# A change to a kernel

A Trainium2 kernel in raw Bass. Each change is traced through the code before it is run; then its result is given, and at the end why.

## The inputs

From the reference program:

~~~python
D_MODEL = 1024
BATCH = 1
SEQ = 512
DEPTH = 2
D_MIX = D_MODEL
W_CONV = D_MIX // 4
W_GLA = D_MIX // 4
W_MLA = D_MIX // 4
W_CFM = D_MIX // 4
SC_WIDTH = 3
GLA_HEADS = 4
GLA_DV = W_GLA // GLA_HEADS
GLA_DK = GLA_DV // 2
GLA_LOWRANK = 16
GLA_TAU = 16.0
GLA_CHUNK = 64
MLA_HEADS = 4
MLA_V_DIM = W_MLA // MLA_HEADS
MLA_NOPE = 64
MLA_ROPE = 32
MLA_Q_RANK = 256
MLA_KV_RANK = 128
ROPE_BASE = 10000.0
Q_BLOCK = 128
CFM_WIDTH = 31
D_FF = 2816
FFN_CONV_WIDTH = 3
DN_ALPHA = (2.0 * DEPTH) ** 0.25
DN_BETA = (8.0 * DEPTH) ** -0.25
EPS = 1e-5
SPLIT_SIZES = (
    W_CONV, W_CONV, W_CONV,
    GLA_HEADS * GLA_DK, GLA_HEADS * GLA_DK, W_GLA, W_GLA,
    GLA_LOWRANK, GLA_LOWRANK,
    MLA_Q_RANK, MLA_KV_RANK, MLA_ROPE,
    2 * W_CFM,
)
D_IN = sum(SPLIT_SIZES)
DEPTH_2 = 1
CTX_LEN = 256
GRID_W = 64
MIX_W = 2 * D_MODEL
SSD_HEADDIM = 64
SSD_W = 3 * MIX_W // 4
SSD_HEADS = SSD_W // SSD_HEADDIM
SSD_GROUPS = 4
SSD_HPG = SSD_HEADS // SSD_GROUPS
SSD_STATE = 128
def setup_inputs(seed=0):
    out = dict(first_inputs(seed))
    for name, value in second_inputs(seed + 1).items():
        if name != "x":
            out[name + "_2"] = value
    return out
def setup_inputs(seed=0):
    import zlib
    import numpy as np
    out = dict(_drawn_inputs(seed))
    spreads = {}
    factors = {'b_gla_a': 8.0,
     'g_gla_head': 6.704,
     'g_mla_q': 6.305,
     'g_mla_kv': 4.272,
     'g_cfm_ln': 5.17,
     'b_cfm_ln': 4.92,
     'g_branch': 3.417,
     'ctx_2': 7.158,
     'c_ctx_2': 8.0,
     'b_mod_2': 2.88,
     'norm1_w_2': 5.312,
     'norm2_w_2': 3.384,
     'conv_b_2': 21.996,
     'd_skip_2': 35.232,
     'ssd_norm_w_2': 6.205,
     'pool_scale_2': 2.799,
     'router_b_2': 6.975,
     'b1_2': 24.877,
     'b2_2': 64.0,
     'final_norm_w_2': 8.148}
    for name, (base, spread) in spreads.items():
        noise = np.random.default_rng([zlib.crc32(name.encode()), seed]).standard_normal(out[name].shape)
        drawn = base * np.exp(spread * noise) if base else spread * noise
        out[name] = jnp.asarray(drawn.astype(out[name].dtype))
    for name, factor in factors.items():
        out[name] = (out[name] * factor).astype(out[name].dtype)
    return out
~~~

## The kernel

This version passes the check below. Parts that the changes do not touch are left out, as marked.

~~~python
from contextlib import ExitStack
import numpy as np
import concourse.bass as bass
from concourse import mybir
P = 128
T = 512
TB = T // P
D = 1024
KD = D // P
DEPTH = 2
D_FF = 2816
KF = D_FF // P
# ... lines 13 to 34 left out
SSD_W = SSD_HEADS * HEAD_W
GW = HPG * HEAD_W
XC = SSD_W // P
SSD_TAPS = 5
DT_W = 2 * SSD_HEADS
EXPERTS = 32
TOP_K = 4
SPLITS = 6
# ... lines 43 to 50 left out
MAX_BLOCKS = T * TOP_K // P + EXPERTS
# ... lines 52 to 64 left out
AX = mybir.AxisListType.X
# ... lines 66 to 94 left out
    def up(self, *names):
        self.n += 1
        for name in names:
            self.note(*name)
        return 1
# ... lines 100 to 103 left out
def build(nc, io, marks, found):
    with ExitStack() as ctx:
        def sb(name, shape, dt=F32):
# ... lines 107 to 109 left out
        pe_done, act_done, dve_done = sem("pe_done"), sem("act_done"), sem("dve_done")
        moe_pe_done, moe_act_done, moe_dve_done = sem("moe_pe_done"), sem("moe_act_done"), sem("moe_dve_done")
        moe_pool_done = sem("moe_pool_done")
        pool_done = sem("pool_done")
        s_iota = sem("iota_loaded")
        s_bias = sem("expert_biases_loaded")
        s_zero = sem("token_rows_cleared")
        s_rows = sem("token_rows_stored")
        s_got = sem("block_rows_gathered")
# ... lines 119 to 128 left out
        s_used = sem("weight_tile_used")
        s_tile = [sem(f"weight_slot{r}_loaded") for r in range(RING)]
        bank_pairs = [ctx.enter_context(nc.psum_tensor(f"bank{i}", [P, 1024], F32)) for i in range(4)]
        banks = [bank_pairs[i // 2][:, i % 2 * 512:(i % 2 + 1) * 512] for i in range(8)]
# ... lines 133 to 140 left out
        xT = sb("xT", [P, KD, T])
        sq = sb("sq", [P, KD, T])
        rows_sb = sb("rows", [P, NROWS])
# ... lines 144 to 154 left out
        def const(name):
            a, n = CONST_AT[name]
            return consts[:, a:a + n]
# ... lines 158 to 167 left out
        def region(n):
            place[0] += n
            assert place[0] <= WORK, place
            return work[:, place[0] - n:place[0]]
        def rows(n, t=T):
            return region(n * t).rearrange("p (c t) -> p c t", t=t)
        def parts(name, n, t):
            region(n * t)
            return nc.alloc_sbuf_tensor_at(name, [P, n, t], F32R, offset=work_at + 4 * (place[0] - n * t))
# ... lines 177 to 249 left out
        xg_hi, xg_lo = parts("xg_hi", KD, P), parts("xg_lo", KD, P)
        act_hi, act_lo = parts("act_hi", KD, P), parts("act_lo", KD, P)
        pick = parts("pick", TB, P)
# ... lines 253 to 263 stand in the diff
        g_part, sig = region(D // 2), region(D // 2)
        u_part = rows(2, D // 2)
        biases_raw = work[:, raw_at:raw_at + 3 * D]
        two_idents = region(EXPERTS)
        slots = region(P)
        rank_e = region(TB)
        meta = region(4)
        gate_next, gate_cur = region(1), region(1)
        row_next, passed = region(1), region(4)
        idx_next, idx_cur = region(1).bitcast(I32), region(1).bitcast(I32)
        slot_row = region(TB)
        token_row = region(TB)
        iota = region(T)
        logits = rows(TB, EXPERTS + TOP_K)
        marked = rows(TB, EXPERTS + TOP_K)
        top8, sought = rows(TB, 8), rows(TB, 8)
# ... lines 280 to 286 stand in the diff
        def blocks_but_last(eng):
            return eng.value_load(table[0:1, 2, 0:1], min_val=EXPERTS - 1, max_val=MAX_BLOCKS - 1)
        def when(*name):
            return marks[name][1] if marks is not None else 1
        def reached(*name):
            return (sems[marks[name][0]], marks[name][1]) if marks is not None else (pe_done, 1)
        def in_turn(i, *name, more=True, back=0):
            key, count = marks[("moe" if more or back else "moe_last",) + name] if marks is not None else ("pe", 1)
            return i * per_turn(key) + (per_turn(key) * (1 - back) + count)
# ... lines 296 to 301 left out
        def bank_of(*name):
            return banks[marks[("bank",) + name][1] if marks is not None else 0]
        @block.sync
        def _(sp):
# ... lines 306 to 314 left out
            n_tiles = io["wstream"].shape[0]
# ... lines 316 to 318 left out
                sp.dma_start(ring[:, n % RING, :], io["wstream"][tile_at(n)]).then_inc(s_tile[n % RING], 16)
# ... lines 320 to 351 left out
        def _(pool):
            pool.wait_ge(dve_done, when("zeros"))
            pool.dma_start(y_rows.rearrange("(g p) d -> p g d", p=P),
                           padc[:].rearrange("p a t -> p (a t)")[:, 0:D].unsqueeze(1).to_broadcast(
                               [P, ROWS_X // P, D])).then_inc(s_put, 16)
            pool.wait_ge(pe_done, when("full", "down", DEPTH - 1, FFN_PARTS - 1, KD - 1))
            pool.dma_start(hc, io["ctx"].rearrange("p (k t) -> p k t", t=CTX)).then_inc(s_ctx, 16)
            pool.wait_ge(act_done, when("norm_out", ("ln2", DEPTH - 1), KD - 1))
            pool.dma_start(residual.rearrange("p (k t) -> p k t", t=T), hT[:]).then_inc(s_res, 16)
# ... lines 361 to 367 stand in the diff
                    pool.dma_start(biases_raw[half * 32:half * 32 + 32, at:at + n], io[name]).then_inc(s_bias, 16)
            did = Count("pool", found)
            nc.gpsimd.iota(slot_row, pattern=[[P, TB]], base=T, channel_multiplier=1,
                           allow_small_or_imprecise_dtypes=True).then_inc(pool_done, did.up())
            nc.gpsimd.iota(token_row, pattern=[[P, TB]], base=-T, channel_multiplier=1,
                           allow_small_or_imprecise_dtypes=True).then_inc(pool_done, did.up(("token_row",)))
            nc.gpsimd.memset(two_idents, 0.0).then_inc(pool_done, did.up())
            pool.wait_ge(pool_done, did.n)
            for half in range(2):
# ... lines 377 to 398 stand in the diff
                    pool.wait_ge(signal, count)
                nc.gpsimd.tensor_tensor(passed[:, n:n + 1], slot_row[:, 0:1], slot_row[:, 0:1], ALU.add).then_inc(
                    moe_pool_done, turn_did.up())
            def pick_slots(turn_did, mark, j, e):
                nc.gpsimd.tensor_copy(slots, iota[:, bass.ds(j * P, P)]).then_inc(mark, turn_did.up())
                nc.gpsimd.tensor_copy(rank_e.unsqueeze(2), rank[:, :, bass.ds(e, 1)]).then_inc(mark, turn_did.up())
                nc.gpsimd.tensor_copy(picks_e[:], picks[:, :, bass.ds(e, 1), :].bitcast(F32).rearrange(
                    "p b e c -> p b (e c)")).then_inc(mark, turn_did.up())
            def block_of(i, ahead):
# ... lines 408 to 419 stand in the diff
                nc.gpsimd.tensor_copy(gate_cur, gate_next).then_inc(moe_pool_done, turn_did.up(("gate_cur",)))
                nc.gpsimd.tensor_copy(idx_cur, idx_next).then_inc(moe_pool_done, turn_did.up())
                if more:
# ... lines 423 to 426 left out
                    nc.gpsimd.tensor_tensor(row_next, meta[:, 0:1], slot_row[:, bass.ds(j, 1)],
                        ALU.add).then_inc(moe_pool_done, turn_did.up())
                    pool.wait_ge(moe_pool_done, own_turn(i, turn_did))
                    nc.gpsimd.tensor_tensor(gate_next, meta[:, 1:2], meta[:, 2:3], ALU.add).then_inc(moe_pool_done,
# ... lines 431 to 452 left out
        def _(pe):
            did = Count("pe", found)
            state = {"job": 0, "tile": 0, "pending": 0, "stream": 0, "mod": 0}
            holder = [None] * 8
            def bank(*name):
                b = state["job"] % 8
                state["job"] += 1
                if holder[b] is not None:
                    pe.wait_ge(*reached("free", *holder[b]))
                holder[b] = name
                found[("bank",) + name] = ("bank", b)
                return banks[b]
            def mm(out, l, r, start, stop, *full):
                ins = nc.tensor.matmul(out, l, r, start=start, stop=stop)
                if full:
                    ins.then_inc(pe_done, did.up(("full",) + full))
                elif state["pending"]:
                    ins.then_inc(s_used, state["pending"])
                    state["pending"] = 0
            def loaded(index):
                n = state["tile"]
                state["tile"] += 1
                found[("tile", n)] = ("tile", index)
                pe.wait_ge(s_tile[n % RING], 16 * (n // RING + 1))
                return ring[:, n % RING, :]
            def tile():
                if state["stream"] == MOD_AT:
                    state["stream"] += 6 * KD
                state["stream"] += 1
                return loaded(state["stream"] - 1)
# ... lines 483 to 494 left out
            def used(n=1):
                state["pending"] += n
            def chunks(name, lhs, rhs, n, m=P, width=T, ready=None):
                out = bank(*name)
                for k in range(n):
                    if ready:
                        pe.wait_ge(*reached(*ready, k))
                    mm(out[0:m, 0:width], lhs(k), rhs(k), k == 0, k == n - 1, *(name if k == n - 1 else ()))
            def norm(tag, src, at, n, ones, center=True, width=T):
# ... lines 504 to 508 left out
                chunks(("var", tag), lambda k: ones, lambda k: squares(width)[:, at + k, :], n, width=width,
                       ready=("square", tag))
# ... lines 511 to 522 left out
            ident, ones, ones_mix, ones_d = const("ident"), const("ones"), const("ones_mix"), const("ones_d")
# ... lines 524 to 662 left out
                def up(t, c, v):
                    hi, lo = split_tile(t)
                    pe.wait_ge(dve_done, when("w_lo", l, t))
                    out = bank("up", l, c, v)
                    for k in range(KD):
                        three(out, hi, lo, h_hi, h_lo, k, k, k == 0, k == KD - 1,
                              *(("up", l, c, v) if k == KD - 1 else ()))
                    did.note("split_used", l, t)
                    used()
# ... lines 672 to 700 left out
            def turn(c):
                for kind, n, src in (("x", TB, conv_x[:, c % 2] if c < XC else b_t[:, c - XC]),
# ... lines 703 to 705 left out
                    for b in range(n):
                        ins = nc.tensor.transpose(out[:, b * P:(b + 1) * P], src[:, b * P:(b + 1) * P], ident)
# ... lines 708 to 730 left out
            def gate_projection(cg, b):
# ... lines 732 to 737 left out
                if b == TB - 1:
                    used(4)
            pool_projection(0)
            pe.wait_ge(dve_done, when("la"))
            out = bank("cs")
            for b in range(NB):
                for d, tri in enumerate((const("upto"), const("from"))):
                    a = b * DT_W + d * SSD_HEADS
                    mm(out[:, a:a + SSD_HEADS], tri, la[:, b, d * SSD_HEADS:(d + 1) * SSD_HEADS], True, True,
# ... lines 747 to 752 stand in the diff
                    pool_projection(POOL_BEFORE[s])
                if kind == "x":
                    c_of = lambda g: c_t[:, g, b * P:(b + 1) * P]
                    out = bank("cb", s)
                    for g in range(GROUPS):
                        mm(out[:, g * P:(g + 1) * P], b_t[:, g, b * P:(b + 1) * P], c_of(g), True, True,
# ... lines 759 to 796 left out
            state["stream"] = after_conv + z_tiles + 5
            for b in range(TB):
                pe.wait_ge(dve_done, when("ynormed", b))
            for c in range(XC):
                out = bank("yt", c)
                for b in range(TB):
                    ins = nc.tensor.transpose(out[:, b * P:(b + 1) * P], ytok[:, b, c * P:(c + 1) * P], ident)
                ins.then_inc(pe_done, did.up(("full", "yt", c)))
            for m in range(KD):
                out = bank("out2", m)
                for k in range(XC + 4):
# ... lines 808 to 811 left out
                    mm(out[:], w[:, k % 8, :], mixed[:, k, :], k == 0, k == XC + 3,
                       *(("out2", m) if k == XC + 3 else ()))
                    if k % 8 == 7:
                        used()
                if m > 0:
# ... lines 817 to 830 stand in the diff
                    for k in range(4):
                        ins = nc.tensor.transpose(out[:, k * P:(k + 1) * P],
                                                  xT[:, half * 4 + k, b * P:(b + 1) * P], ident)
                    ins.then_inc(pe_done, did.up(("full", "h2t", b, half)))
            pe.wait_ge(dve_done, when("chosen"))
            out = bank("rank")
            for b in range(TB + 1):
# ... lines 838 to 853 stand in the diff
                                           stop=b == TB - 1)
                return ins
            def x_turned(half):
                out = banks[(6, 0)[half]]
                for k in range(4):
# ... lines 859 to 869 stand in the diff
            pe.wait_ge(pool_done, when("second_pick"))
            def expert_block(i, more):
                turn_did = Count("pe", found, ("moe" if more else "moe_last",))
                def bias(out, at):
                    for n in range(2):
                        ins = nc.tensor.matmul(out[n][:], sel, biases[:, at + n * 512:at + (n + 1) * 512], start=True,
                                               stop=False)
                    return ins
                def product(t, left_hi, left_lo, out, k):
                    pe.wait_ge(s_lo, i * MOE_TILES + (t + 1))
                    hi, lo = w_hi[t % SPLITS], w_lo[t % SPLITS]
                    for p, (l, r) in enumerate(((left_hi, hi), (left_hi, lo), (left_lo, hi))):
                        for n in range(2):
                            ins = nc.tensor.matmul(out[n][:], l[:, k, :], r[:, n * 512:(n + 1) * 512], start=False,
                                                   stop=(k, p) == (KD - 1, 2))
                    ins.then_inc(s_freed, 1)
                def act_turned(half):
                    pe.wait_ge(moe_dve_done, in_turn(i, "act", half, more=more))
                    for k in range(4):
                        ins = nc.tensor.transpose(banks[6 + half][:, k * P:(k + 1) * P],
# ... lines 890 to 900 left out
                for k in range(KD):
                    product(KD + k, xg_hi, xg_lo, banks[2:4], k)
# ... lines 903 to 905 left out
                bias(banks[4:6], 2 * D).then_inc(moe_pe_done, turn_did.up(("y_bias",)))
                pe.wait_ge(moe_dve_done, in_turn(i, "act_lo", 0, more=more))
                for k in range(3):
                    product(2 * KD + k, act_hi, act_lo, banks[4:6], k)
                if more:
# ... lines 911 to 917 stand in the diff
                    x_turned(1).then_inc(moe_pe_done, turn_did.up(("x_t", 1)))
                pe.wait_ge(moe_dve_done, in_turn(i, "act_lo", 1, more=more))
                for k in range(4, KD):
                    product(2 * KD + k, act_hi, act_lo, banks[4:6], k)
# ... lines 922 to 929 left out
            for m in range(KD):
                out = bank("sums", m)
                for b in range(TB):
                    ins = nc.tensor.transpose(out[:, b * P:(b + 1) * P], h2[:, b, m * P:(m + 1) * P], ident)
# ... lines 934 to 936 left out
        def _(act):
# ... lines 938 to 1283 left out
            nc.scalar.activation(rs_tok[:], sumsq[:], ACT.Sqrt, bias=const("eps2"),
                scale=1.0 / SSD_W).then_inc(act_done, did.up(("tok_dev",)))
            for g in range(4):
                act.wait_ge(pe_done, when("full", "poolw", g))
                act.wait_ge(act_done, did.n)
                nc.scalar.activation(mixed[:, XC + g, :], bank_of("poolw", g)[:], ACT.Copy, scale=col2("pool_scale",
                    g)).then_inc(act_done, did.up(("free", "poolw", g), ("mixed", XC + g)))
            for c in range(XC):
                act.wait_ge(pe_done, when("full", "yt", c))
# ... lines 1293 to 1298 stand in the diff
                    ("x2",), k)))
# ... lines 1300 to 1316 stand in the diff
                act.wait_ge(s_tile[t % RING], i * (16 * MOE_TILES // RING) + 16 * (n_tiles // RING + t // RING + 1))
                if t >= SPLITS:
                    act.wait_ge(s_freed, i * MOE_TILES + (t + 1 - SPLITS))
                nc.scalar.activation(w_hi[t % SPLITS], ring[:, t % RING, :], ACT.Copy).then_inc(s_hi, 1)
            act.wait_ge(pe_done, when("full", "h2t", TB - 1, 1))
            act.wait_ge(dve_done, when("normed_all", ("x2",)))
# ... lines 1323 to 1334 stand in the diff
                def sigmoid(half):
                    act.wait_ge(moe_dve_done, in_turn(i, "g_part", half, more=more))
                    nc.scalar.activation(sig, g_part, ACT.Sigmoid, scale=SWIGLU_ALPHA).then_inc(moe_act_done,
                        turn_did.up(("sig", half)))
                def round_act(half):
                    act.wait_ge(moe_pe_done, in_turn(i, "act_t", half, more=more))
                    nc.scalar.activation(act_hi[:, 4 * half:4 * half + 4, :], by_slot(6 + half),
                        ACT.Copy).then_inc(moe_act_done, turn_did.up(("act_hi", half)))
                for t in range(SPLITS, KD + SPLITS):
# ... lines 1344 to 1383 left out
        def _(dve):
# ... lines 1385 to 1520 left out
                    nc.vector.tensor_copy(qc[0:NOPE, h, :], src[0:NOPE, :]).then_inc(dve_done, did.up(("free", "qh",
                        l, h)))
# ... lines 1523 to 1785 left out
            nc.vector.tensor_tensor(wdec[:], wdec[:], dt[:], ALU.mult).then_inc(dve_done, did.up(("free", "total")))
# ... lines 1787 to 1868 left out
                        nc.vector.tensor_copy(st, src).then_inc(dve_done, did.up(("free", "st", s, g), ("state", s)))
                    else:
                        dve.wait_ge(dve_done, did.n)
                        nc.vector.tensor_tensor(st, st, src, ALU.add).then_inc(dve_done, did.up(("free", "st", s, g),
                            ("state", s)))
# ... lines 1874 to 1915 left out
            nc.vector.reciprocal(rs_tok[:], rs_tok[:]).then_inc(dve_done, did.up())
            for b in range(TB):
# ... lines 1918 to 1926 stand in the diff
                    0:1], in1=hT[:, m, :], op0=ALU.mult, op1=ALU.add).then_inc(dve_done, did.up(("free", "out2", m),
                    ("mixer_out", m)))
            rms_scaled(("x2",), xT, hT, lambda k: gains[:, 2, k:k + 1])
            dve.wait_ge(pe_done, when("full", "out2", KD - 1))
# ... lines 1931 to 1944 stand in the diff
                dve.wait_ge(dve_done, did.n)
                nc.vector.tensor_copy(sought[:, b, 0:TOP_K], top8[:, b, 0:TOP_K]).then_inc(dve_done, did.up())
                dve.wait_ge(dve_done, did.n)
                nc.vector.tensor_scalar(gate[:, b, :], logits[:, b, 0:EXPERTS], top8[:, b, 0:1], None,
                    ALU.subtract).then_inc(dve_done, did.up(("logits_less_max",)))
                dve.wait_ge(dve_done, did.n)
                nc.vector.match_replace(marked[:, b, :], sought[:, b, :], logits[:, b, :], PICKED).then_inc(dve_done,
                    did.up())
# ... lines 1953 to 1961 stand in the diff
            dve.wait_ge(dve_done, did.n)
            nc.vector.tensor_reduce(gate_sum, gate, AX, ALU.add).then_inc(dve_done, did.up())
# ... lines 1964 to 1966 left out
            nc.vector.tensor_tensor(gate, gate, gate_sum.unsqueeze(2).to_broadcast([P, TB, EXPERTS]),
                ALU.mult).then_inc(dve_done, did.up())
            dve.wait_ge(pe_done, when("full", "rank"))
            src = bank_of("rank")
            dve.wait_ge(dve_done, did.n)
            nc.vector.scalar_tensor_tensor(out=rank, in0=src[:, 0:TB * EXPERTS].rearrange("p (b e) -> p b e",
                e=EXPERTS), scalar=1.0, in1=chosen, op0=ALU.add, op1=ALU.mult).then_inc(dve_done, did.up())
# ... lines 1974 to 1979 stand in the diff
                in1=token_row.unsqueeze(2).to_broadcast([P, TB, EXPERTS]), op0=ALU.mult, op1=ALU.add).then_inc(dve_done,
                did.up())
            nc.vector.tensor_copy(picks[:, :, :, 1], gate).then_inc(dve_done, did.up())
            dve.wait_ge(dve_done, did.n)
# ... lines 1984 to 2031 stand in the diff
                nc.vector.memset(above[:, 0:1], 0.0).then_inc(primed, per_turn(key))
                dve.wait_ge(primed, per_turn(key))
            nc.vector.tensor_copy(table[r], table_f[r]).then_inc(dve_done, did.up(("table",)))
            dve.wait_ge(dve_done, did.n)
            by_slot = lambda b: banks[b].rearrange("p (k s) -> p k s", s=P)
            def rest_of_tile(i, t):
# ... lines 2038 to 2052 stand in the diff
                    pairs = bank_pairs[half][:].rearrange("p (n two) -> p n two", two=2)
                    u = u_part[:, half, :]
                    dve.wait_ge(s_freed, i * MOE_TILES + (half + 1) * KD)
# ... lines 2056 to 2110 left out
def _mod_parts():
# ... lines 2112 to 2121 left out
    assert first == 6 * KD, first
_mod_parts()
SCAN = [(0, "c", 0), (1, "c", 1), (0, "c", 1), (1, "c", 0)]
for _b in range(TB):
# ... lines 2126 to 2131 stand in the diff
    out, left = [], TWO_PI
    for bits in (10, 11, 24):
        e = np.floor(np.log2(left))
        unit = 2.0 ** (e + 1 - bits)
        part = np.floor(left / unit) * unit if bits < 24 else float(np.float32(left))
        out.append(float(part))
# ... lines 2138 to 2149 left out
    full = -(-k // 8) * 8
# ... lines 2151 to 2155 left out
def layer_tiles(inp, l):
# ... lines 2157 to 2165 left out
    pick = lambda n: cut[n] if n in cut else cut[n[:-1]][:, int(n[-1]) * P:(int(n[-1]) + 1) * P]
# ... lines 2167 to 2173 left out
    up = np.zeros((P, 512), w.dtype)
# ... lines 2175 to 2198 left out
def block2_tiles(inp):
# ... lines 2200 to 2204 left out
    router = np.concatenate([inp["router_w_2"][0], np.zeros((D, P - EXPERTS), w.dtype)], 1)
    return [_tiles(inp["w_mod_2"][0]), _tiles(dtw), _tiles(xbc), z, _tiles(pool), pw[None], _tiles(inp["w_out_2"][0]), _tiles(router)]
def layout(inputs):
# ... lines 2208 to 2218 left out
    rows = [inp["dt_bias_2"], inp["a_log_2"], inp["d_skip_2"], inp["router_b_2"]]
# ... lines 2220 to 2222 left out
    return {"x": np.ascontiguousarray(inp["x"][0].T.reshape(KD, P, T).transpose(1, 0, 2).reshape(P, KD * T)),
            "positions": inp["positions"], "cols": np.concatenate(cols, 1), "consts": constants(),
            "wstream": np.concatenate(tiles, 0), "iota": np.tile(np.arange(T, dtype=np.float32), (P, 1)),
# ... lines 2226 to 2229 left out
def kernel(**inputs):
# ... lines 2231 to 2233 left out
    def program(marks):
        nc = _bacc.Bacc("TRN2", target_bir_lowering=False, num_devices=1)
        io = {n: nc.dram_tensor(f"in_{n}", a.shape, mybir.dt.from_np(a.dtype), kind="ExternalInput").ap()
              for n, a in arrays.items()}
        io["out"] = nc.dram_tensor("out_h", (P, KD * T), F32, kind="ExternalOutput").ap()
# ... lines 2239 to 2245 left out
~~~

## The check

Each version is built for the chip and then run in the instruction-level simulator with its race detector on. The run must end, and the outputs must be finite and agree with the reference within bounds. A version can fail by a data race, a semaphore race, a deadlock, NaN or inf, wrong values, a read of memory that it has not written, or a refusal by the build. The simulator fills memory that was never written with NaN and refuses most reads of bytes that still belong to an earlier tile.

## Change 1, to the kernel above

~~~diff
--- before.py
+++ after.py
@@ -253,11 +253,13 @@
         sel = parts("sel", 1, P)[:, 0, :]
         picks = parts("picks", TB * EXPERTS, 4)[:].rearrange("p (b e) c -> p b e c", e=EXPERTS)
         picks_e = parts("picks_e", TB, 4)
-        biases = parts("biases", 1, 3 * D)[:, 0, :]
         w_parts = [nc.alloc_sbuf_tensor_at(f"w_part{i}", [P, TILE], F32R, offset=x_at + 4 * i * TILE)[:] for i in range(8)]
         w_parts += [parts(f"w_part{8 + i}", 1, TILE)[:, 0, :] for i in range(2 * SPLITS - 8)]
         w_hi, w_lo = w_parts[0::2], w_parts[1::2]
+        biases = parts("biases", 1, 3 * D)[:, 0, :]
         h2 = rows(TB, D)
+        pick_first = act_lo[:, 0:TB, :]
+        picks_e_first = act_lo[:, TB, 0:4 * TB].rearrange("p (b c) -> p b c", c=4)
         raw_at = place[0]
         block_rows = region(D)
         y_slot = region(D)
@@ -280,7 +282,9 @@
         chosen, gate, rank = rows(TB, EXPERTS), rows(TB, EXPERTS), rows(TB, EXPERTS)
         gate_sum = region(TB)
         n_blk, blk_end, above = region(EXPERTS), region(EXPERTS), region(EXPERTS)
-        of_block = rows(MAX_BLOCKS + 1, EXPERTS)
+        of_block = region(EXPERTS)
+        tab = region(2)
+        logits_t = u_part[0:EXPERTS, 0, :]
         table_f = rows(4, MAX_BLOCKS + 1)
         table = rows(4, MAX_BLOCKS + 1).bitcast(I32)
         block = ctx.enter_context(nc.Block())
@@ -361,7 +365,7 @@
             pool.wait_ge(s_res, 16)
             pool.wait_ge(dve_done, when("gated", Z_BESIDE - 1))
             pool.dma_start(hT[:], residual.rearrange("p (k t) -> p k t", t=T)).then_inc(s_res, 16)
-            pool.wait_ge(pe_done, when("full", "out2", KD - 1))
+            pool.wait_ge(pe_done, when("full", "yt", XC - 1))
             pool.dma_start(iota, io["iota"]).then_inc(s_iota, 16)
             for half in range(2):
                 for at, name, n in ((0, "b1", 2 * D), (2 * D, "b2", D)):
@@ -377,22 +381,12 @@
                 r = slice(half * 32, half * 32 + 32)
                 nc.gpsimd.tensor_copy(two_idents[r, :], const("ident")[r, r]).then_inc(pool_done, did.up())
             pool.wait_ge(pool_done, did.n)
+            pool.wait_ge(pe_done, when("full", "out2", KD - 1))
             nc.gpsimd.tensor_copy(sel, two_idents[:, 0:1].to_broadcast([P, P])).then_inc(pool_done,
                 did.up(("first_sel",)))
             def gather():
                 nc.gpsimd.indirect_dma_start(out=block_rows, out_offset=None, in_=x_rows[:, :],
                     in_offset=bass.IndirectOffsetOnAxis(ap=idx_next, axis=0)).then_inc(s_got, 16)
-            pool.wait_ge(act_done, when("first_meta_kept"))
-            nc.gpsimd.tensor_tensor(row_next, meta[:, 0:1], slot_row[:, 0:1], ALU.add).then_inc(pool_done, did.up())
-            nc.gpsimd.tensor_tensor(gate_next, meta[:, 1:2], meta[:, 2:3], ALU.add).then_inc(pool_done, did.up())
-            pool.wait_ge(pool_done, did.n)
-            nc.gpsimd.tensor_copy(idx_next, row_next).then_inc(pool_done, did.up())
-            pool.wait_ge(pool_done, did.n)
-            pool.wait_ge(s_zero, 16)
-            pool.wait_ge(s_rows, 16)
-            pool.wait_ge(dve_done, when("biases"))
-            gather()
-            pool.wait_ge(pe_done, when("first_x_t"))
             pool.wait_ge(dve_done, when("table"))
             def after(turn_did, n, *waits):
                 for signal, count in waits:
@@ -408,12 +402,21 @@
                 e = pool.value_load(table[0:1, 0, bass.ds(i + ahead, 1)], min_val=0, max_val=EXPERTS - 1)
                 return e, pool.value_load(table[0:1, 1, bass.ds(i + ahead, 1)], min_val=0, max_val=TB - 1)
             e, j = block_of(0, 1)
-            pool.wait_ge(pe_done, when("first_meta"))
+            pool.wait_ge(dve_done, when("picks_e"))
             pick_slots(did, pool_done, j, e)
             pool.wait_ge(pool_done, did.n)
             for b in range(TB):
                 nc.gpsimd.tensor_scalar(pick[:, b, :], slots, rank_e[:, b:b + 1], None,
                     ALU.is_equal).then_inc(pool_done, did.up(("second_pick",)))
+            pool.wait_ge(act_done, when("first_meta_kept"))
+            nc.gpsimd.tensor_tensor(row_next, meta[:, 0:1], slot_row[:, 0:1], ALU.add).then_inc(pool_done, did.up())
+            nc.gpsimd.tensor_tensor(gate_next, meta[:, 1:2], meta[:, 2:3], ALU.add).then_inc(pool_done, did.up())
+            pool.wait_ge(pool_done, did.n)
+            nc.gpsimd.tensor_copy(idx_next, row_next).then_inc(pool_done, did.up())
+            pool.wait_ge(pool_done, did.n)
+            pool.wait_ge(s_zero, 16)
+            pool.wait_ge(s_rows, 16)
+            pool.wait_ge(dve_done, when("biases"))
             def route(i, more):
                 turn_did = Count("pool", found, ("moe" if more else "moe_last",))
                 after(turn_did, 0, (moe_pool_done, own_turn(i, turn_did)), (s_put, i * 16 + 16))
@@ -747,6 +750,9 @@
                        *(("cs",) if (b, d) == (NB - 1, 1) else ()))
             mm(bank("total")[:, 0:NB * DT_W], ones, la.rearrange("p b n -> p (b n)"), True, True, "total")
             pool_projection(1)
+            for i in range(PAD_TILES):
+                loaded(io["wstream"].shape[0] - PAD_TILES + i)
+                used()
             pe.wait_ge(act_done, when("conv_out", "x", XC + 2 * GROUPS - 1))
             for s, (d, kind, b) in enumerate(SCAN):
                 if kind == "c" and s in POOL_BEFORE:
@@ -817,14 +823,14 @@
                     running("var", ("x2",), sq, m - 1, ("square", ("x2",)))
             running("var", ("x2",), sq, KD - 1, ("square", ("x2",)))
             w = tile().rearrange("p (k m) -> p k m", m=P)
-            out = bank("router")
+            chunks(("router",), lambda k: w[:, k, 0:EXPERTS], lambda k: xT[:, k, :], KD, EXPERTS,
+                   ready=("norm_out", ("x2",)))
+            used()
+            pe.wait_ge(dve_done, when("logits_t"))
+            out = bank("logits")
             for b in range(TB):
-                for k in range(KD):
-                    if b == 0:
-                        pe.wait_ge(act_done, when("norm_out", ("x2",), k))
-                    mm(out[:, b * EXPERTS:(b + 1) * EXPERTS], xT[:, k, b * P:(b + 1) * P], w[:, k, 0:EXPERTS],
-                       k == 0, k == KD - 1, *(("router",) if (b, k) == (TB - 1, KD - 1) else ()))
-            used()
+                mm(out[:, b * EXPERTS:(b + 1) * EXPERTS], logits_t[:, b * P:(b + 1) * P], ident[0:EXPERTS, 0:EXPERTS],
+                   True, True, *(("logits",) if b == TB - 1 else ()))
             for b in range(TB):
                 for half in range(2):
                     out = bank("h2t", b, half)
@@ -838,16 +844,12 @@
                 for c in range(min(b + 1, TB)):
                     mm(out[:, b * EXPERTS:(b + 1) * EXPERTS], const("before") if c == b else ones, chosen[:, c, :],
                        c == 0, c == min(b, TB - 1), *(("rank",) if (b, c) == (TB, TB - 1) else ()))
-            n_tiles = io["wstream"].shape[0]
-            while state["stream"] < n_tiles:
-                tile()
-                used()
+            assert state["stream"] == io["wstream"].shape[0] - PAD_TILES
             for b in range(8):
                 if holder[b] is not None:
                     pe.wait_ge(*reached("free", *holder[b]))
                     holder[b] = None
-            nc.tensor.matmul(banks[0][:, 0:2], ident, ident[:, 0:2], start=True, stop=True)\
-              .then_inc(s_used, state["pending"])
+            assert state["pending"] == 0
             def meta_of_slots():
                 for b in range(TB):
                     ins = nc.tensor.matmul(banks[7][:, 0:4], pick[:, b, :], picks_e[:, b, :], start=b == 0,
@@ -859,11 +861,27 @@
                     ins = nc.tensor.transpose(out[:, k * P:(k + 1) * P],
                                               block_rows[:, (half * 4 + k) * P:(half * 4 + k + 1) * P], ident)
                 return ins
+            def first_x_of_slots(half):
+                out = banks[(6, 0)[half]]
+                for k in range(4):
+                    c = half * 4 + k
+                    for b in range(TB):
+                        ins = nc.tensor.matmul(out[:, k * P:(k + 1) * P], h2[:, b, c * P:(c + 1) * P],
+                                               pick_first[:, b, :].bitcast(F32), start=b == 0, stop=b == TB - 1)
+                ins.then_inc(pe_done, did.up(("first_x_t", half)))
             pe.wait_ge(dve_done, when("first_pick"))
-            meta_of_slots().then_inc(pe_done, did.up(("first_meta",)))
-            pe.wait_ge(s_got, 16)
-            x_turned(0)
-            x_turned(1).then_inc(pe_done, did.up(("first_x_t",)))
+            pe.wait_ge(act_done, when("h2_row", TB - 1, 1))
+            first_x_of_slots(0)
+            pe.wait_ge(dve_done, when("block_table"))
+            for i in range(2):
+                ins = nc.tensor.matmul(banks[5][0:1, i * P:(i + 1) * P], tab[:, i:i + 1], ident, start=True, stop=True)
+            ins.then_inc(pe_done, did.up(("table_turned",)))
+            first_x_of_slots(1)
+            pe.wait_ge(dve_done, when("picks_e"))
+            for b in range(TB):
+                ins = nc.tensor.matmul(banks[7][:, 0:4], pick_first[:, b, :], picks_e_first[:, b, :], start=b == 0,
+                                       stop=b == TB - 1)
+            ins.then_inc(pe_done, did.up(("first_meta",)))
             pe.wait_ge(dve_done, when("table"))
             pe.wait_ge(dve_done, when("first_xg_kept"))
             pe.wait_ge(dve_done, when("biases"))
@@ -911,7 +929,7 @@
                     pe.wait_ge(moe_act_done, in_turn(i, "meta_kept", more=more))
                 act_turned(1)
                 if more:
-                    pe.wait_ge(s_got, i * 16 + 32)
+                    pe.wait_ge(s_got, i * 16 + 16)
                     x_turned(0).then_inc(moe_pe_done, turn_did.up(("x_t", 0)))
                 product(2 * KD + 3, act_hi, act_lo, banks[4:6], 3)
                 if more:
@@ -1293,6 +1311,9 @@
                 act.wait_ge(act_done, did.n)
                 nc.scalar.activation(mixed[:, c, :], bank_of("yt", c)[:], ACT.Copy, scale=col2("ssd_norm_w",
                     c)).then_inc(act_done, did.up(("free", "yt", c), ("mixed", c)))
+            act.wait_ge(s_bias, 64)
+            act.wait_ge(dve_done, when("biases_cleared"))
+            nc.scalar.activation(biases[0:64, :], biases_raw[0:64, :], ACT.Copy).then_inc(act_done, did.up(("biases_hi",)))
             for k in range(KD):
                 act.wait_ge(dve_done, when("mixer_out", k))
                 nc.scalar.activation(sq[:, k, :], hT[:, k, :], ACT.Square).then_inc(act_done, did.up(("square",
@@ -1300,17 +1321,15 @@
             deviation(("x2",), "eps2")
             shifted(("x2",), xT, xT, KD, lambda k: modv[:, 3 * KD + k, 0:1])
             for b in range(TB):
+                if b == TB // 2:
+                    act.wait_ge(dve_done, when("logits_less_max"))
+                    act.wait_ge(act_done, did.n)
+                    nc.scalar.activation(gate, gate, ACT.Exp).then_inc(act_done, did.up(("gate_exp",)))
                 for half in range(2):
                     act.wait_ge(pe_done, when("full", "h2t", b, half))
                     act.wait_ge(act_done, did.n)
                     nc.scalar.activation(h2[:, b, half * 512:(half + 1) * 512], bank_of("h2t", b, half),
                         ACT.Copy).then_inc(act_done, did.up(("h2_row", b, half), ("free", "h2t", b, half)))
-            act.wait_ge(s_bias, 64)
-            act.wait_ge(dve_done, when("biases_cleared"))
-            nc.scalar.activation(biases[0:64, :], biases_raw[0:64, :], ACT.Copy).then_inc(act_done, did.up(("biases_hi",)))
-            act.wait_ge(dve_done, when("logits_less_max"))
-            act.wait_ge(act_done, did.n)
-            nc.scalar.activation(gate, gate, ACT.Exp).then_inc(act_done, did.up(("gate_exp",)))
             n_tiles = io["wstream"].shape[0]
             by_slot = lambda b: banks[b].rearrange("p (k s) -> p k s", s=P)
             def round_tile(i, t):
@@ -1323,12 +1342,12 @@
             for t in range(SPLITS):
                 act.wait_ge(s_tile[t % RING], 16 * (n_tiles // RING + t // RING + 1))
                 nc.scalar.activation(w_hi[t % SPLITS], ring[:, t % RING, :], ACT.Copy).then_inc(s_hi, 1)
+            for half in range(2):
+                act.wait_ge(pe_done, when("first_x_t", half))
+                nc.scalar.activation(xg_hi[:, 4 * half:4 * half + 4, :], by_slot((6, 0)[half]),
+                    ACT.Copy).then_inc(act_done, did.up(("first_xg_hi", half)))
             act.wait_ge(pe_done, when("first_meta"))
             nc.scalar.activation(meta, banks[7][:, 0:4], ACT.Copy).then_inc(act_done, did.up(("first_meta_kept",)))
-            act.wait_ge(pe_done, when("first_x_t"))
-            for half in range(2):
-                nc.scalar.activation(xg_hi[:, 4 * half:4 * half + 4, :], by_slot((6, 0)[half]),
-                    ACT.Copy).then_inc(act_done, did.up(("first_xg_hi", half)))
             act.wait_ge(dve_done, when("table"))
             def expert_block(i, more):
                 turn_did = Count("act", found, ("moe" if more else "moe_last",))
@@ -1918,9 +1937,15 @@
                 dve.wait_ge(dve_done, did.n)
                 nc.vector.tensor_scalar(ytok[:, b, :], ytok[:, b, :], rs_tok[:, b:b + 1], None,
                     ALU.mult).then_inc(dve_done, did.up(("ynormed", b)))
+            dve.wait_ge(pe_done, when("full", "yt", XC - 1))
+            nc.vector.memset(biases.bitcast(F32), 0.0).then_inc(dve_done, did.up(("biases_cleared",)))
             for m in range(KD):
                 if m == 0:
                     dve.wait_ge(s_res, 32)
+                if m == 1:
+                    dve.wait_ge(act_done, when("biases_hi"))
+                    nc.vector.tensor_tensor(biases[32:64, :], biases_raw[32:64, :], biases[32:64, :].bitcast(F32),
+                        ALU.subtract).then_inc(dve_done, did.up(("biases",)))
                 dve.wait_ge(pe_done, when("full", "out2", m))
                 dve.wait_ge(dve_done, did.n)
                 nc.vector.scalar_tensor_tensor(out=hT[:, m, :], in0=bank_of("out2", m)[:], scalar=modv[:, 2 * KD + m,
@@ -1931,14 +1956,16 @@
             dve.wait_ge(dve_done, did.n)
             nc.vector.memset(logits[:, :, EXPERTS:], NO_LOGIT).then_inc(dve_done, did.up())
             nc.vector.memset(sought[:, :, TOP_K:], NO_LOGIT).then_inc(dve_done, did.up())
-            nc.vector.memset(biases.bitcast(F32), 0.0).then_inc(dve_done, did.up(("biases_cleared",)))
             nc.vector.memset(picks[:, :, :, 3:4].bitcast(F32), 0.0).then_inc(dve_done, did.up())
             dve.wait_ge(pe_done, when("full", "router"))
-            dve.wait_ge(dve_done, did.n)
-            nc.vector.tensor_tensor(logits[:, :, 0:EXPERTS], bank_of("router")[:,
+            nc.vector.tensor_copy(logits_t, bank_of("router")[0:EXPERTS, :]).then_inc(dve_done, did.up(("logits_t",),
+                ("free", "router")))
+            dve.wait_ge(pe_done, when("full", "logits"))
+            dve.wait_ge(dve_done, did.n)
+            nc.vector.tensor_tensor(logits[:, :, 0:EXPERTS], bank_of("logits")[:,
                 0:TB * EXPERTS].rearrange("p (b e) -> p b e", e=EXPERTS),
                 row("router_b").unsqueeze(1).to_broadcast([P, TB, EXPERTS]), ALU.add).then_inc(dve_done,
-                did.up(("free", "router")))
+                did.up(("free", "logits")))
             for b in range(TB):
                 dve.wait_ge(dve_done, did.n)
                 nc.vector.max(top8[:, b, :], logits[:, b, 0:EXPERTS]).then_inc(dve_done, did.up())
@@ -1953,9 +1980,6 @@
             dve.wait_ge(dve_done, did.n)
             nc.vector.tensor_scalar(chosen, marked[:, :, 0:EXPERTS], PICKED, None, ALU.is_equal).then_inc(dve_done,
                 did.up(("chosen",)))
-            dve.wait_ge(act_done, when("biases_hi"))
-            nc.vector.tensor_tensor(biases[32:64, :], biases_raw[32:64, :], biases[32:64, :].bitcast(F32),
-                ALU.subtract).then_inc(dve_done, did.up(("biases",)))
             dve.wait_ge(act_done, when("gate_exp"))
             dve.wait_ge(dve_done, did.n)
             nc.vector.tensor_tensor(gate, gate, chosen, ALU.mult).then_inc(dve_done, did.up())
@@ -1974,6 +1998,42 @@
             dve.wait_ge(dve_done, did.n)
             nc.vector.tensor_scalar(rank, rank, -1.0, None, ALU.add).then_inc(dve_done, did.up())
             dve.wait_ge(s_iota, 16)
+            dve.wait_ge(dve_done, did.n)
+            for b in range(TB):
+                nc.vector.tensor_scalar(pick_first[:, b, :], iota[:, 0:P], rank[:, b, 0:1], None,
+                    ALU.is_equal).then_inc(dve_done, did.up(("first_pick",)))
+            count = src[:, TB * EXPERTS:(TB + 1) * EXPERTS]
+            dve.wait_ge(dve_done, did.n)
+            nc.vector.memset(n_blk, 1.0).then_inc(dve_done, did.up())
+            for j in range(1, TB):
+                dve.wait_ge(dve_done, did.n)
+                nc.vector.tensor_scalar(above, count, j * P + 0.5, None, ALU.is_gt).then_inc(dve_done,
+                    did.up(("free", "rank")))
+                dve.wait_ge(dve_done, did.n)
+                nc.vector.tensor_tensor(n_blk, n_blk, above, ALU.add).then_inc(dve_done, did.up())
+            dve.wait_ge(dve_done, did.n)
+            one = const("ones")[:, 0:1]
+            dve.wait_ge(pool_done, when("token_row"))
+            nc.vector.tensor_tensor_scan(blk_end, one.to_broadcast([P, EXPERTS]), n_blk, float(T), ALU.mult,
+                ALU.add).then_inc(dve_done, did.up())
+            r = slice(0, 1)
+            dve.wait_ge(dve_done, did.n)
+            nc.vector.tensor_scalar(of_block, blk_end, slot_row[:, 0:1], None, ALU.is_le).then_inc(dve_done, did.up())
+            dve.wait_ge(dve_done, did.n)
+            nc.vector.tensor_reduce(tab[:, 0:1], of_block, AX, ALU.add).then_inc(dve_done, did.up())
+            dve.wait_ge(dve_done, did.n)
+            nc.vector.tensor_tensor(of_block, of_block, n_blk, ALU.mult).then_inc(dve_done, did.up())
+            dve.wait_ge(dve_done, did.n)
+            nc.vector.tensor_reduce(tab[:, 1:2], of_block, AX, ALU.add).then_inc(dve_done, did.up())
+            dve.wait_ge(dve_done, did.n)
+            nc.vector.tensor_tensor(tab[:, 1:2], slot_row[:, 0:1], tab[:, 1:2], ALU.subtract).then_inc(dve_done, did.up())
+            nc.vector.tensor_scalar(tab[:, 0:1], tab[:, 0:1], EXPERTS - 1.0, None, ALU.min).then_inc(dve_done, did.up())
+            dve.wait_ge(dve_done, did.n)
+            nc.vector.tensor_scalar(tab[:, 1:2], tab[:, 1:2], -float(T), TB - 1.0, ALU.add, ALU.min).then_inc(dve_done,
+                did.up(("block_table",)))
+            nc.vector.tensor_scalar(table_f[r, 2, :], blk_end[r, EXPERTS - 1:EXPERTS].to_broadcast([1,
+                MAX_BLOCKS + 1]), -1.0 - T, None, ALU.add).then_inc(dve_done, did.up())
+            nc.vector.memset(table_f[r, 3, :], 0.0).then_inc(dve_done, did.up())
             dve.wait_ge(pool_done, when("token_row"))
             dve.wait_ge(dve_done, did.n)
             nc.vector.scalar_tensor_tensor(out=picks[:, :, :, 0], in0=rank, scalar=-1.0,
@@ -1984,48 +2044,10 @@
             nc.vector.tensor_tensor(picks[:, :, :, 2], gate, picks[:, :, :, 1].bitcast(F32), ALU.subtract).then_inc(
                 dve_done, did.up())
             dve.wait_ge(dve_done, did.n)
-            nc.vector.tensor_copy(picks_e[:], picks[:, :, 0, :].bitcast(F32)).then_inc(dve_done, did.up())
-            for b in range(TB):
-                nc.vector.tensor_scalar(pick[:, b, :], iota[:, 0:P], rank[:, b, 0:1], None,
-                    ALU.is_equal).then_inc(dve_done, did.up(("first_pick",)))
-            count = src[:, TB * EXPERTS:(TB + 1) * EXPERTS]
-            dve.wait_ge(dve_done, did.n)
-            nc.vector.memset(n_blk, 1.0).then_inc(dve_done, did.up())
-            for j in range(1, TB):
-                dve.wait_ge(dve_done, did.n)
-                nc.vector.tensor_scalar(above, count, j * P + 0.5, None, ALU.is_gt).then_inc(dve_done,
-                    did.up(("free", "rank")))
-                dve.wait_ge(dve_done, did.n)
-                nc.vector.tensor_tensor(n_blk, n_blk, above, ALU.add).then_inc(dve_done, did.up())
-            dve.wait_ge(dve_done, did.n)
-            one = const("ones")[:, 0:1]
-            nc.vector.tensor_tensor_scan(blk_end, one.to_broadcast([P, EXPERTS]), n_blk, 0.0, ALU.mult,
-                ALU.add).then_inc(dve_done, did.up())
-            r = slice(0, 1)
-            number = iota[r, 0:MAX_BLOCKS + 1]
-            dve.wait_ge(dve_done, did.n)
-            nc.vector.tensor_tensor(of_block[r], blk_end[r].unsqueeze(1).to_broadcast([1, MAX_BLOCKS + 1, EXPERTS]),
-                number.unsqueeze(2).to_broadcast([1, MAX_BLOCKS + 1, EXPERTS]), ALU.is_le).then_inc(dve_done,
-                did.up())
-            dve.wait_ge(dve_done, did.n)
-            nc.vector.tensor_reduce(table_f[r, 0, :], of_block[r], AX, ALU.add).then_inc(dve_done, did.up())
-            dve.wait_ge(dve_done, did.n)
-            nc.vector.tensor_tensor(of_block[r], of_block[r], n_blk[r].unsqueeze(1).to_broadcast([1, MAX_BLOCKS + 1,
-                EXPERTS]), ALU.mult).then_inc(dve_done, did.up())
-            dve.wait_ge(dve_done, did.n)
-            nc.vector.tensor_reduce(table_f[r, 1, :], of_block[r], AX, ALU.add).then_inc(dve_done, did.up())
-            dve.wait_ge(dve_done, did.n)
-            nc.vector.tensor_tensor(table_f[r, 1, :], number, table_f[r, 1, :], ALU.subtract).then_inc(dve_done,
-                did.up())
-            dve.wait_ge(dve_done, did.n)
-            nc.vector.tensor_scalar(table_f[r, 0, :], table_f[r, 0, :], EXPERTS - 1.0, None,
-                ALU.min).then_inc(dve_done, did.up())
-            dve.wait_ge(dve_done, did.n)
-            nc.vector.tensor_scalar(table_f[r, 1, :], table_f[r, 1, :], TB - 1.0, None, ALU.min).then_inc(dve_done,
-                did.up())
-            nc.vector.tensor_scalar(table_f[r, 2, :], blk_end[r, EXPERTS - 1:EXPERTS].to_broadcast([1,
-                MAX_BLOCKS + 1]), -1.0, None, ALU.add).then_inc(dve_done, did.up())
-            nc.vector.memset(table_f[r, 3, :], 0.0).then_inc(dve_done, did.up())
+            nc.vector.tensor_copy(picks_e_first, picks[:, :, 0, :].bitcast(F32)).then_inc(dve_done, did.up(("picks_e",)))
+            dve.wait_ge(pe_done, when("table_turned"))
+            for i in range(2):
+                nc.vector.tensor_copy(table_f[r, i, :], banks[5][r, i * P:i * P + MAX_BLOCKS + 1]).then_inc(dve_done, did.up())
             dve.wait_ge(dve_done, did.n)
             for primed, key in ((moe_pe_done, "pe"), (moe_act_done, "act"), (moe_dve_done, "dve"),
                                 (moe_pool_done, "pool")):
@@ -2038,15 +2060,19 @@
                 dve.wait_ge(s_hi, i * MOE_TILES + (t + 1))
                 nc.vector.tensor_tensor(w_lo[t % SPLITS], ring[:, t % RING, :], w_hi[t % SPLITS].bitcast(F32),
                                         ALU.subtract).then_inc(s_lo, 1)
-            for t in range(SPLITS):
+            def rest_of_first_tile(t):
                 dve.wait_ge(s_hi, t + 1)
                 nc.vector.tensor_tensor(w_lo[t % SPLITS], ring[:, t % RING, :], w_hi[t % SPLITS].bitcast(F32),
                                         ALU.subtract).then_inc(s_lo, 1)
+            for t in range(SPLITS // 2):
+                rest_of_first_tile(t)
             for half in range(2):
                 c = slice(4 * half, 4 * half + 4)
                 dve.wait_ge(act_done, when("first_xg_hi", half))
                 nc.vector.tensor_tensor(xg_lo[:, c, :], by_slot((6, 0)[half]), xg_hi[:, c, :].bitcast(F32),
                     ALU.subtract).then_inc(dve_done, did.up(("first_xg_kept",)))
+            for t in range(SPLITS // 2, SPLITS):
+                rest_of_first_tile(t)
             def expert_block(i, more):
                 turn_did = Count("dve", found, ("moe" if more else "moe_last",))
                 def swiglu(half):
@@ -2126,6 +2152,7 @@
     SCAN += [(0, "x", _b), (1, "x", TB - 1 - _b)]
 Z_BESIDE = 8
 POOL_BEFORE = {2: 2, 2 * CB: 3}
+PAD_TILES = 5
 SCAN_PREV = {s: s - 2 for s in range(2, len(SCAN))}
 SCAN_BEFORE_X = {s: s - 1 if s > 2 * CB else None for s in range(2 * CB, len(SCAN))}
 def _parts():
~~~

### Trace

1. The diff in order.
   - Layout: `biases` moves behind `w_parts` 8 to 11. `pick_first` and `picks_e_first` are views of `act_lo`.
   - `of_block` shrinks. `tab` is new, and `logits_t` is a view of `u_part`.
   - Pool: the iota and bias loads start at `yt` instead of `out2`, while `sel` still waits for `out2`. The first gather is gone. The second pick now precedes the first reads of `meta`.
   - PE: 5 pad tiles are taken before the scan. The router is computed turned, then "logits" turns it back. `first_x_of_slots` fills banks 6 and 0, `tab` is turned into bank 5, and first meta goes to bank 7. The `s_got` target drops by 16.
   - ACT: biases and Exp move earlier, and `first_xg_hi` now precedes `first_meta_kept`.
   - DVE: the biases work is earlier, the block table is computed across partitions, and the first tiles are split around `xg_lo`.
   - `PAD_TILES = 5`.

2. Layout. Moving `biases` (3D) behind four TILE parts keeps the sum, so `h2` and `raw_at` stay. `biases_raw` spans 3D: `block_rows` D, `y_slot` D, `g_part` and `sig` D/2 each. `u_part` starts right after it, so `logits_t` does not touch the raw biases. `act_lo[:, TB, 0:16]` is row 4, clear of `pick_first` in rows 0 to 3.

3. Early writes. Could `biases`, `biases_raw`, `iota` or the Pool iotas hit something `out2` still reads? The DVE clear and the Pool loads wait for `full yt XC-1`, by which time `ytok` has been read. Where `mixed` lies is left out. `sel`, lower in the work area, keeps the `out2` wait. The printed lines show no overlap.

4. Biases chain. The clear waits for `yt`. ACT waits for `s_bias` 64 (4 loads of 16) and `biases_cleared`, then writes partitions 0..63. DVE at m=1 waits for `biases_hi` and subtracts on 32..63, with both SBUF inputs in one quadrant. ACT issued every `yt` evacuation before this wait, and `out2` 0 needs only `mixed`. No cycle appears.

5. Pad tiles. Five `loaded` calls run before any release. `RING` divides 24 by the `16 * MOE_TILES // RING` count. Even at RING=6, the fifth pad replaces the tile before `pool_projection(1)`'s if that projection holds one tile; its body is left out. `pending` goes out on the next mm without a full mark. After the router, `used()` sets 1, and logits b=0 (not full) releases it, so the assert on `pending` holds. The stream total is not printed.

6. Router. Left is `w[:, k, 0:32]`, right is `xT[:, k, :]`, and out is [32, 512] in one bank. DVE copies it to `logits_t`. Each turn multiplies [32,128] against `ident[0:32, 0:32]` and gives [128, 32]. Columns b*32 match the old layout. Each start clears bits only, and nothing accumulates across columns. "free router" and "free logits" both exist.

7. Exp at b=2. ACT waits for `logits_less_max`, DVE needs `full logits`, and PE issues that before any `h2t`. No cycle.

8. Table. `slot_row[:,0]` is 512+p and the scan starts at 512. With n_blk = 1,2,1: blk_end = 513,515,516. Block 0: none are ≤ 512, so expert 0, j = 512-0-512 = 0. Block 2: only 513 ≤ 514, so expert 1, j = 514-1-512 = 1. Block 48 uses partition 48 and is clamped. Row 2 subtracts 1+512. Turning: lhsT [128,1] against `ident` gives [1,128], and 49 columns are read. DVE waits for `token_row` and `table_turned`. Correct.

9. First block. `h2` (tokens × dims) against `pick_first` (tokens × slots) yields dims × slots, what the turned gather gave; empty slots become zero. PE waits for `first_pick` and `h2_row` 3,1. Groups in a bank are sequential, so no partial sum loses its bits. `picks_e_first` is written by DVE before PE's `picks_e` wait.

10. Gather count. The first gather is now the one in route(0), so its signal is 16 and `i*16+16` matches. `x_rows` readiness waits still sit ahead of it on Pool.

11. Bank 7. ACT reads it for `first_meta_kept`. PE's turn 0 overwrites it. `second_pick` used to follow `first_meta_kept` on Pool and no longer does; `first_xg_kept` also no longer implies it. Products wait for `s_lo`, and tile 6 needs ACT's turn-0 rounding, issued after the meta copy. The Trainium skill states ScalarE's queue is strict FIFO, so this gap closes in practice.

12. `meta` in SBUF. Pool now issues `second_pick` first, then waits for `first_meta_kept` and reads `meta[:, 0:1]`, `meta[:, 1:2]` and `meta[:, 2:3]`. What holds back ACT's turn-0 write of `meta`? Before the change, PE's `pe.wait_ge(pool_done, when("second_pick"))` covered those reads, since Pool issued them earlier and waited on `did.n`. Now the mark has a lower count than the reads. PE's other entry waits are `table`, `first_xg_kept` and `biases`, all DVE; ACT's is `table`. None of them depends on the reads.

13. Could turn 0 supply the order? PE's `s_got` wait of 16 follows the gather and so the reads, but it stands after `in_turn(i, "meta_kept")`, which is past the overwrite. Waits with `back=1` give i*per_turn + count, which the priming memset satisfies at i=0. The `gate_cur` mark comes after the reads, but its waiters are left out. The in-turn meta write and its waits are also left out. In later turns the pick of the previous turn gives the order; turn 0 has only `second_pick`.

14. Weighing. Arithmetic, shapes and counts close. The open item is the write-after-read on `meta` between Pool's first reads and ACT's turn-0 copy: the old order came through `second_pick`, and no printed line replaces it. An unseen wait on `gate_cur` could close it. Pool may also still be held by its `table` wait and picks while nothing holds ACT on its behalf. The forecast is a data race, with considerable doubt.

Verdict before the run: it fails with a data race (chance of passing: 46 in 100).

### Result

The version failed with a data race.

~~~text
RaceCondition: Single-core race (core 0)
WRITE(sb_work) without proper synchronization with prior op READ(sb_work) which is Pool instruction #28, but this WRITE is only synchronized with Pool instructions through #27.
Prior Instruction I-1264 :  PL TensorTensor wait:S[act_done]>=1140 out=[dt.float32@sb_work_set+20794:[[26016, 128], [1, 1]]] in=[dt.float32@sb_work_set+20788:[[26016, 128], [1, 1]], dt.float32@sb_work_set+20801:[[26016, 128], [1, 1]]] op=AluOpType.add  update:S[pool_done]++1
Current Instruction I-13184 : ACT Activation wait:S[moe_pe_done]>=R[Activation_tmp_13181] out=[dt.float32@sb_work_set+20788:[[26016, 128], [1, 4]]] in=[dt.float32@bank3_set+512:[[1024, 128], [1, 4]], 0, 1, 0] func=ActivationFunctionType.Copy  update:S[moe_act_done]++1
~~~

## Trying a fix

Step 12 found it: I-1264 is Pool's `row_next` read of `meta` (+20788), instruction #28, and I-13184 is ACT's copy from `bank3_set+512`, bank 7, ordered through #27 only. PE's entry wait must cover both reads, so the mark goes on `gate_next`.

~~~diff
--- before.py
+++ after.py
@@ -411,5 +411,6 @@
             pool.wait_ge(act_done, when("first_meta_kept"))
             nc.gpsimd.tensor_tensor(row_next, meta[:, 0:1], slot_row[:, 0:1], ALU.add).then_inc(pool_done, did.up())
-            nc.gpsimd.tensor_tensor(gate_next, meta[:, 1:2], meta[:, 2:3], ALU.add).then_inc(pool_done, did.up())
+            nc.gpsimd.tensor_tensor(gate_next, meta[:, 1:2], meta[:, 2:3], ALU.add).then_inc(pool_done,
+                did.up(("first_meta_read",)))
             pool.wait_ge(pool_done, did.n)
             nc.gpsimd.tensor_copy(idx_next, row_next).then_inc(pool_done, did.up())
@@ -886,5 +887,5 @@
             pe.wait_ge(dve_done, when("first_xg_kept"))
             pe.wait_ge(dve_done, when("biases"))
-            pe.wait_ge(pool_done, when("second_pick"))
+            pe.wait_ge(pool_done, when("first_meta_read"))
             def expert_block(i, more):
                 turn_did = Count("pe", found, ("moe" if more else "moe_last",))
~~~

The new count lies above `second_pick` and includes both reads of `meta`, and ACT's overwrite follows PE through `moe_pe_done`. It also puts `first_meta_kept` before PE reuses bank 7, the gap of step 11. No cycle appears, because PE issues `first_meta` before this wait. No count or space changes. What remains is a second fault in unprinted turn code that this race hid, so passing is likely but not certain. Chance of passing: 86 in 100.

The patched version passed the check.

The patched version passed, so the run bears out the cause and shows no second fault; it was not run on a chip. The patch cures the fault and keeps every part of change 1. It orders somewhat more than needed: PE's products, which do not touch `meta`, also wait for Pool's adds. An ACT wait on the same mark before its `expert_block` would be another place for the order on `meta`; bank 7 would then still rest on the argument of step 11, which leans on left-out lines of the turn. The patch that passed orders bank 7 as well, so its run does not test that argument.

## Why change 1 failed

The deciding rule lies in the code's own semaphore counts: a wait covers only the instructions up to its mark. Before change 1, Pool issued both reads of `meta` and passed `pool.wait_ge(pool_done, did.n)` ahead of the pick, so `second_pick` implied them.

The Trainium skill's architecture page says engines run in parallel and synchronise only through semaphores, so the hazard is real on a chip. Overwritten `meta` would give wrong rows or gates. How often a chip would lose this race was not measured.

The trace in hindsight. The forecast was right. Step 12 decided it by comparing the `second_pick` mark with the moved reads; step 13 ruled out `s_got` and the primed waits.

Step 14 is false in "Pool may also still be held by its `table` wait and picks while nothing holds ACT on its behalf": ACT's write needs PE's turn, and PE waits for `second_pick`, after Pool's `table` wait and picks.

Step 5's `RING` remark was a guess, as the value of `RING` and the body of `pool_projection` are left out. Step 13 left open whether an unseen wait on `gate_cur` protects the write, and assumed the order of later turns; the failing run settles that nothing protected this write. The patched version, which keeps the pads, table and early biases, passed.

To carry over. When reads move behind the instruction whose semaphore mark lets another engine go on, compare that mark's count with the reads' new places, and check the first turn apart from the loop, where waits primed in advance are met by the priming instruction and do not order the waiter behind the turn work that they count later.
